# A change to a kernel

A Trainium2 kernel in raw Bass. Each change is traced through the code before it is run; then its result is given, and at the end why.

## The inputs

From the reference program:

~~~python
D_MODEL = 1024
BATCH = 1
SEQ = 512
DEPTH = 2
CTX_LEN = 256
GRID_W = 64
N_MIXERS = 4
GROUP_W = D_MODEL // N_MIXERS
D_MIX = GROUP_W * N_MIXERS
HEAD_DIM = 64
HG_DK = 64
HG_DV = 64
HG_HEADS = GROUP_W // HG_DV
HG_CHUNK = 64
GA_HEADS = GROUP_W // HEAD_DIM
GA_KV = GA_HEADS // 2
DF_V = 64
DF_QK = DF_V // 2
DF_HEADS = GROUP_W // DF_V
WN_HEADS = GROUP_W // HEAD_DIM
WN_KV = WN_HEADS // 2
WINDOW = 128
Q_BLOCK = 128
ROPE_THETA = 10000.0
LN_EPS = 1e-5
RMS_EPS = 1e-6
IN_WIDTHS = (
    HG_HEADS * HG_DK, HG_HEADS * HG_DV, HG_HEADS * HG_DK, HG_HEADS * HG_DK,
    GA_HEADS * HEAD_DIM, GA_KV * HEAD_DIM, GA_KV * HEAD_DIM,
    DF_HEADS * 2 * DF_QK, DF_HEADS * 2 * DF_QK, DF_HEADS * DF_V,
    WN_HEADS * HEAD_DIM, WN_KV * HEAD_DIM, WN_KV * HEAD_DIM,
    D_MIX,
)
IN_WIDTH = sum(IN_WIDTHS)
SPLIT_AT = tuple(int(v) for v in np.cumsum(IN_WIDTHS)[:-1])
DEPTH_2 = 1
MIX_W = D_MODEL // N_MIXERS
N_Q_HEADS = MIX_W // HEAD_DIM
N_KV_HEADS = 2
GMLP_GROUPS = 4
def setup_inputs(seed=0):
    out = dict(first_inputs(seed))
    for name, value in second_inputs(seed + 1).items():
        if name != "x":
            out[name + "_2"] = value
    return out
def setup_inputs(seed=0):
    import zlib
    import numpy as np
    out = dict(_drawn_inputs(seed))
    spreads = {}
    factors = {'ctx': 2.81,
     'b_ada': 4.551,
     'hg_lb_logits': 8.0,
     'hg_norm_g': 23.847,
     'ga_q_norm_g': 27.336,
     'ga_k_norm_g': 26.377,
     'df_lambda': 5.825,
     'df_subln_g': 35.593,
     'wn_sink': 64.0}
    for name, (base, spread) in spreads.items():
        noise = np.random.default_rng([zlib.crc32(name.encode()), seed]).standard_normal(out[name].shape)
        drawn = base * np.exp(spread * noise) if base else spread * noise
        out[name] = __import__('jax').numpy.asarray(drawn.astype(out[name].dtype))
    for name, factor in factors.items():
        out[name] = (out[name] * factor).astype(out[name].dtype)
    return out
~~~

## The kernel

This version passes the check below. Parts that the changes do not touch are left out, as marked.

~~~python
import math
from contextlib import ExitStack
import numpy as np
import concourse.bass as bass
from concourse import mybir
from concourse.alu_op_type import AluOpType as ALU
F32 = mybir.dt.float32
U8 = mybir.dt.uint8
I32 = mybir.dt.int32
F32R = mybir.dt.float32r
ACT = mybir.ActivationFunctionType
AX = mybir.AxisListType.X
P = 128
D = 1024
KT = D // P
SEQ, CTX = 512, 256
TOK = SEQ + CTX
LT, CT = SEQ // P, CTX // P
TT = LT + CT
DEPTH = 2
GRID_W = 64
HD = 64
DQ = 32
NH, NKV = 4, 2
IN_W = 3840
C_AQ, C_AI, C_FF, C_FB, C_B, C_C, C_CV, C_D, C_G = 0, 256, 512, 768, 1024, 1536, 2048, 2304, 2816
# ... lines 27 to 36 left out
ARENA = 50632
LOG_FLOOR = 1e-19
N_LEVELS = 9
FIRST_STATE = 7
FM2 = (768, 896, 1548, 1804, 1676, 1932, 2316, 2572, 2444, 2700, 2060, 2188)
N1, N2, BS, CB, CW, SW, BG = 0, 8, 16, 20, 22, 84, 90
BRANCHES = ("cmp", "sel", "win")
# ... lines 44 to 58 left out
    def at(self, *name):
        assert name in self.value or not self.counted, name
        return self.sem, self.value.get(name, 1)
    def now(self):
        return self.sem, self.count
# ... lines 64 to 73 left out
    def at(self, *name):
        assert name in self.value or not self.counted, name
        return self.sem, self.value.get(name, 1)
    def now(self):
        return self.sem, self.count
class Weights:
# ... lines 80 to 82 left out
    def add(self, key, source, dims, split=False):
# ... lines 84 to 90 left out
    def view(self, *key):
        return self.view_of(self.place[key])
# ... lines 93 to 97 left out
def alongside(main, n_main, filler, n_filler):
    done = 0
    for i, _ in enumerate(main):
        while done * n_main < (i + 1) * n_filler:
            if next(filler, None) is None:
                break
            done += 1
    for _ in filler:
        pass
def run(stream):
    for _ in stream:
        pass
def bc(ap, axis, shape):
    return ap.unsqueeze(axis).to_broadcast(shape)
# ... lines 112 to 117 left out
def list_weights(ring, a):
    def rows(key, w, c0, n, per=2):
        v = w.rearrange("(k p) n -> p k n", p=P)
        for i in range(KT // per):
            ring.add(key + (i,), v[:, per * i:per * i + per, c0:c0 + n], (per, n))
    def cols(key, w, c0, split=False):
        v = w.rearrange("(k p) n -> p k n", p=P)
        ring.add(key, v[:, :, c0:c0 + P], (KT, P), split)
    def wide(key, w, k):
        ring.add(key, w[k * P:(k + 1) * P, :].rearrange("p (k n) -> p k n", k=1), (1, D), True)
    for n in range(4):
        rows(("ada", 0, n), a["w_ada"][0], 512 * n, 512)
# ... lines 130 to 144 stand in the diff
            for l_, n in later_ada(l):
                rows(("ada", l_, n), a["w_ada"][l_], 512 * n, 512)
# ... lines 147 to 173 left out
def build(nc, a, out):
    ctx = ExitStack()
    with ctx:
        def sem(name):
            return ctx.enter_context(nc.semaphore(name))
        base = ctx.enter_context(nc.sbuf_tensor("arena", [P, ARENA], F32))
# ... lines 180 to 202 left out
        at = 0
# ... lines 204 to 208 left out
        R_HT, R_WORK, R_V, R_G, R_QK, R_RING, R_TMP = regions
        def tile(name, shape, dt=F32):
            return ctx.enter_context(nc.sbuf_tensor(name, [P] + shape, dt))
        ident = tile("ident", [P])
        level_mask = tile("level_mask", [7, P], U8)
# ... lines 214 to 225 left out
        lam_rows, lam = tile("lam_rows", [4, DQ]), tile("lam", [8])
        rec_all, rec_c = tile("rec_all", [3, TT, NH]), tile("rec_c", [TT, NH, 2])
        stats_n = tile("stats_n", [3, TT * NH])
        psum = ctx.enter_context(nc.psum_tensor("psum", [P, 8, 512], F32))
        psum_flat = psum[:].rearrange("p b n -> p (b n)")
        def bank(b):
            return psum[:, b, :]
        slots = [R_RING.cut(SLOT) for _ in range(N_SLOTS)]
        ring = Weights(slots, [sem(f"weights_{i}") for i in range(N_SLOTS)])
# ... lines 235 to 237 left out
        h_t = R_HT.cut(KT, TOK)
        gated = R_G.cut(TT, D)
        q_b, q_c, q_d = R_QK.cut(TT, 256), R_QK.cut(TT, 256), R_QK.cut(TT, 256)
# ... lines 241 to 243 left out
        raw = [R_TMP.cut(512), R_TMP.cut(512)]
# ... lines 245 to 250 left out
        att = R_WORK.cut(2, TT, P)
# ... lines 252 to 254 left out
        q_s, kf_s, kb_s, o_a = R_WORK.cut(TOK), R_WORK.cut(TOK), R_WORK.cut(TOK), R_WORK.cut(TT, 256)
# ... lines 256 to 332 left out
        x_stored, out_stored, block2_loaded = loads("x_stored"), loads("out_stored"), loads("block2_loaded")
        stage_ended = steps("stage_ended")
        mm_done, turn_done = steps("products_by_pe"), steps("transposes_by_pe")
        scan_mm, att_mm = steps("scan_products_by_pe"), steps("attention_products_by_pe")
        setup_act, setup_dve = steps("setup_by_act"), steps("setup_by_dve")
        ada_act, ada_dve = steps("ada_rows_by_act"), steps("ada_columns_by_dve")
        h_act, h_dve = steps("modulated_by_act"), steps("modulated_by_dve")
        rows_act, rows_dve, rows_pool = steps("rows_read_by_act"), steps("heads_by_dve"), steps("context_queries_by_pool")
        keys_act = steps("keys_turned_by_act")
        scan_act, scan_dve, scan_pool = steps("scan_by_act"), steps("scan_by_dve"), steps("scan_cleared_by_pool")
        lam_act, lam_dve = steps("lambda_by_act"), steps("lambda_by_dve")
# ... lines 344 to 349 left out
        gate_act = steps("gate_rows_by_act")
# ... lines 351 to 365 left out
        def last_q_of(l):
            return TT if l < DEPTH - 1 else LT
# ... lines 368 to 371 left out
        def scan_groups(l):
            return 4 if l < DEPTH - 1 else 2
# ... lines 374 to 376 left out
            uses = [("level", level, g) for level in range(-1, FIRST_STATE) for g in range(scan_groups(l))]
# ... lines 378 to 383 left out
        def state_terms(l, j):
            terms = [(e_s[FIRST_STATE % 2][:, 0, j * P:(j + 1) * P], states[:, STATE_AT["pair"] + (j ^ 1), :])]
            if j < LT:
                terms.append((e_s[(FIRST_STATE + 1) % 2][:, 0, j * P:(j + 1) * P], states[:, STATE_AT["half"] + (1 - j // 2), :]))
                for d in range(2):
# ... lines 389 to 395 stand in the diff
        def raw_turn(l, tag, m):
            return {"b": 0, "c": TT, "d": 2 * TT}[tag] + m
        def raw_user(l, n):
            tag = "bcd"[n // TT]
            return l, tag, n % TT
        LAST_BLOCK = {"q": 1, "ng": 0}
        def product_ready(tag, l, m, last):
            if m == last:
                return mm_done.at("weights", ring.number(tag, l, LAST_BLOCK.get(tag, KT // 2 - 1)))
            return mm_done.at("tile", tag, l, m)
        def keys_ready(tag, l, m):
            if m < LT or HEADS[tag][3]:
                return rows_dve.at("k", tag, l, m)
            return rows_act.at("raw", tag, l, m)
        def placed(tag, q):
            if tag == "c":
                return q.rearrange("p (i g d) -> p i g d", i=2, g=2)
            return q.rearrange("p (g i d) -> p i g d", i=2, g=2)
        def in_groups(rows):
            return rows.rearrange("p (i g d) -> p i g d", i=2, g=2)
        def attention_steps(l):
            out_ = []
            if l == 2:
                for m in range(LT):
                    for kind in BRANCHES:
                        for e in range(2):
                            out_.append((kind, m, e))
                return out_
            for kind in "cbd":
                for m in range(last_q_of(l)):
                    for e in range(4 if kind == "c" else 2):
                        out_.append((kind, m, e))
            return out_
# ... lines 429 to 436 left out
        def columns(kind, m):
            if kind == "cmp":
                return 0, N_CMP
            lo_tile, hi_tile = window(kind, m)
            return (0, hi_tile * P) if kind in BRANCHES else (SEQ - (hi_tile - lo_tile) * P, TOK)
        def blocks_of(kind, m):
            lo_tile, hi_tile = window(kind, m)
# ... lines 444 to 532 left out
        def tensor_program(pe):
            free = {}
            def bank_free(b, steps_value):
                free[b] = steps_value
            def open_bank(b):
                for s, v in free.pop(b, []):
                    pe.wait_ge(s, v)
            def stage_end(n):
                pe.drain().then_inc(stage_ended(("pe", n)), 1)
                pe.wait_ge(stage_ended.sem, 3 * n)
                free.clear()
# ... lines 544 to 582 left out
            def product_pieces(tag, l, m, b, lhs, last, first):
                for k in range(KT):
                    if first and k % 2 == 0:
                        pe.wait_ge(*ring.landed(tag, l, k // 2))
                    mm = pe.matmul(bank(b), lhs[:, k, m * P:(m + 1) * P], ring.view(tag, l, k // 2)[:, k % 2, :], start=k == 0, stop=k == KT - 1)
                    if last and k % 2:
                        mm.then_inc(mm_done(("weights", ring.number(tag, l, k // 2))), 1)
                    if k == KT - 1 and not last:
                        mm.then_inc(mm_done(("tile", tag, l, m)), 1)
                    if k % 2:
                        yield True
            def scan_inputs(l, t):
                for name, s, t0, t1 in hg_tiles(l):
# ... lines 596 to 607 stand in the diff
                    for g in range(0, scan_groups(l), 2):
                        for hh in range(2):
                            open_bank(banks["level", level, g + hh])
                        lo_tile, hi_tile = group_tiles(g)
                        for j in range(lo_tile, hi_tile):
                            for hh in range(2):
                                rows, cols = slice(64 * hh, 64 * hh + 64), slice(j * P, (j + 1) * P)
                                at_j = (j - lo_tile) * P
                                mm = pe.matmul(bank(banks["level", level, g + hh])[:, at_j:at_j + P], keys[rows, cols], queries[rows, cols], start=True, stop=True)
                                if j == hi_tile - 1:
                                    mm.then_inc(scan_mm(("level", l, t, level, g + hh)), 1)
                        for hh in range(2):
                            bank_free(banks["level", level, g + hh], [evacuated(g + hh)])
# ... lines 621 to 636 left out
                pe.wait_ge(*scan_act.at("ln", l, t))
                pe.wait_ge(*scan_dve.at("k", l, t))
                level_mm(-1, e_s[1][:, 1], q_s, lambda g: scan_act.at("base", l, t, g))
                yield True
                yield True
# ... lines 642 to 648 stand in the diff
                    lo_tile, hi_tile = group_tiles(2 * g)
                    turn_rows_of(e_s[FIRST_STATE % 2][:, 1], range(lo_tile, hi_tile), ("pair", g))
                yield True
                pe.wait_ge(*scan_dve.at("e", l, t, FIRST_STATE + 1))
                turn_rows_of(e_s[(FIRST_STATE + 1) % 2][:, 1], range(LT), ("half",))
                pe.wait_ge(*rows_act.at("row", "ai", l, TT - 1))
                for g in range(scan_groups(l) // 2):
                    lo_tile, hi_tile = group_tiles(2 * g)
                    make_states(("pair", g), [[(ROWS_AT["pair"] + j, j)] for j in range(lo_tile, hi_tile)])
                yield True
                pe.wait_ge(*scan_dve.at("context", l, t))
                turn_rows_of([e_k[:, d, c * P:(c + 1) * P] for d in range(2) for c in range(CT)], range(2 * CT), ("context",))
                make_states(("half",), [[(ROWS_AT["half"] + 2 * i + j, 2 * i + j) for j in range(2)] for i in range(2)])
# ... lines 662 to 668 stand in the diff
                    open_bank(b)
                    for n, (q_, state) in enumerate(state_terms(l, j)):
# ... lines 671 to 673 left out
                    mm.then_inc(scan_mm(("o", l, t, j)), 1)
                    bank_free(b, [scan_act.at("o", l, t, j)])
                yield True
            def turn_keys(l, tag, m):
                n_q, n_k, d, _ = HEADS[tag]
# ... lines 679 to 681 left out
                pe.wait_ge(*keys_ready(tag, l, m))
                transposes(raw[i][:, n_q * d:(n_q + n_k) * d], n_k * d // P, b).then_inc(turn_done(("k", tag, l, m)), 1)
                bank_free(b, [keys_act.at("k", tag, l, m)])
            def stream(l, t):
                tiles = stream_tiles(t)
                for p, (tag, m) in enumerate(tiles):
# ... lines 688 to 706 stand in the diff
                kind, m, e = attention_steps(l)[k]
                n = tile_number(l, k)
                b = banks["q", n]
                q = {"b": q_b, "c": q_c, "d": q_d}.get(kind, q_2)[:, m, :]
# ... lines 711 to 717 left out
            def scores(l, k):
                kind, m, e = attention_steps(l)[k]
                n = tile_number(l, k)
                lo_tile, hi_tile = window(kind, m)
# ... lines 722 to 778 left out
            def attend(l):
                steps_, banks = attention_steps(l), turn_banks(l)
                prepare(l, 0, banks)
                for i in range(len(steps_) + 4):
                    if i + 2 < len(steps_) and steps_[i + 2][2] == 0:
                        prepare(l, i + 2, banks)
                    if i < len(steps_):
                        scores(l, i)
                    turns = turns_of(l, i - 2) if 0 <= i - 2 < len(steps_) else []
                    if turns:
                        turn_weights(l, i - 2, turns[0:2], banks)
                    if 0 <= i - 3 < len(steps_):
                        sum_values(l, i - 3)
                    if turns:
                        turn_weights(l, i - 2, turns[2:], banks)
                    if 0 <= i - 4 < len(steps_) and steps_[i - 4][2] == last_e(steps_[i - 4][0]):
                        turn_heads(l, i - 4, banks)
                    yield True
# ... lines 797 to 804 left out
            def layer_end(l):
# ... lines 806 to 829 left out
                if l < DEPTH - 1:
                    pe.wait_ge(*tail_dve.at("z", l, last_q - 1))
# ... lines 832 to 847 stand in the diff
                        b = turned_bank(which, m, half)
                        open_bank(b)
                        pe.wait_ge(*rms_act.at("row", which, m))
                        transposes(raw[half], 4, b).then_inc(turn_done(("xn", which, m, half)), 1)
# ... lines 852 to 861 left out
            def product_rows_2(tag, m):
                b, rows = m % 2, slice(m * P, (m + 1) * P)
                per = SLOT // WIDTH[tag]
                for k in range(KT):
# ... lines 866 to 872 left out
                    else:
# ... lines 874 to 877 left out
                        dst = bank(b)[:, 0:WIDTH[tag]]
# ... lines 879 to 1054 left out
            pe.wait_ge(*constants.at("all"))
            pe.transpose(bank(0)[:, 0:72], stage[0:72, :], ident[0:72, 0:72]).then_inc(turn_done(("cols_a",)), 1)
            bank_free(0, [setup_act.at("cols_a")])
            run(ada([(0, n) for n in range(4)]))
# ... lines 1059 to 1071 stand in the diff
        for m in range(LT):
            LATER_2.append((4 + m + m // 2, 1, "mix", m))
# ... lines 1074 to 1079 left out
        def scalar_program(act):
            def copy(dst, src):
                return act.activation(dst, src, ACT.Copy)
            def stage_end(n):
                act.drain().then_inc(stage_ended(("act", n)), 1)
                act.wait_ge(stage_ended.sem, 3 * n)
# ... lines 1086 to 1095 left out
            def modulate(l, m):
                act.wait_ge(*turn_done.at("x", l, m, 0))
                if l > 0:
                    act.wait_ge(*product_ready("out1", l - 1, m, last_q_of(l - 1) - 1))
                v, b = 0 if m < LT else 1, 4 + (2 * m) % 4
                for j in range(4):
                    x = act.activation(h_t[:, j, m * P:(m + 1) * P], bank(b)[:, j * P:(j + 1) * P], ACT.Identity,
# ... lines 1103 to 1112 stand in the diff
                banks = scan_banks(l)
                def exps(level):
                    h, n = 1 << level, TOK if level < 8 else SEQ
                    E = e_s[level % 2]
# ... lines 1117 to 1124 left out
                        act.wait_ge(*scan_mm.at("level", l, t, level - 2, scan_groups(l) - 1))
# ... lines 1126 to 1138 left out
                for g in range(scan_groups(l)):
                    lo_tile, hi_tile = group_tiles(g)
                    act.wait_ge(*scan_mm.at("level", l, t, -1, g))
                    copy(att[:, g % 2, lo_tile:hi_tile, :],
                         bank(banks["level", -1, g])[:, 0:(hi_tile - lo_tile) * P].rearrange("p (j n) -> p j n", n=P)).then_inc(scan_act(("base", l, t, g)), 1)
# ... lines 1144 to 1146 left out
                for level in range(FIRST_STATE + 1):
                    exps(level + 1)
                    if level == FIRST_STATE:
                        act.wait_ge(*scan_pool.at("states", l, t))
                        for g in range(scan_groups(l) // 2):
                            lo_tile, hi_tile = group_tiles(2 * g)
# ... lines 1153 to 1158 left out
                for g in range(scan_groups(l) // 2):
                    lo_tile, hi_tile = group_tiles(2 * g)
# ... lines 1161 to 1171 left out
            def turn_keys(l, tag, m):
                n_q, n_k, d, _ = HEADS[tag]
# ... lines 1174 to 1178 left out
            def stream(l, t):
                tiles = stream_tiles(t)
                for p, (tag, m) in enumerate(tiles):
                    if p >= 2 and tiles[p - 2][0] in HEADS:
                        turn_keys(l, *tiles[p - 2])
                    ps = bank(m % 2)
                    act.wait_ge(*product_ready(tag, l, m, TT - 1))
                    if tag in ("ai", "cv"):
                        copy((v_a if tag == "ai" else v_c)[:, m, :], ps[:, 0:256]).then_inc(rows_act(("row", tag, l, m)), 1)
                    else:
                        n_q, n_k, d, _ = HEADS[tag]
                        n = (n_q + n_k) * d
                        c0 = 0 if m < last_q_of(l) else n_q * d
                        i = raw_turn(l, tag, m)
                        if i >= 2 and i % (2 * TT) >= 2:
                            before = raw_user(l, i - 2)
                            act.wait_ge(*turn_done.at("k", before[1], l, before[2]))
                            if before[2] >= LT and before[2] < last_q_of(l):
                                act.wait_ge(*rows_pool.at("q", before[1], l, before[2]))
                        x = copy(raw[i % 2][:, c0:n], ps[:, c0:n])
                        if tag != "c":
                            x.then_inc(rows_act(("raw", tag, l, m)), 1)
                            x = copy((v_b if tag == "b" else v_d)[:, m, :], ps[:, n:512])
                            x.then_inc(rows_act(("row", tag, l, m)), 1)
# ... lines 1203 to 1218 stand in the diff
                kind, m, e = attention_steps(l)[k]
# ... lines 1220 to 1254 left out
            def attend(l):
                steps_, banks = attention_steps(l), turn_banks(l)
                prepare(l, 0, banks)
                for i in range(len(steps_) + 4):
                    if i + 2 < len(steps_) and steps_[i + 2][2] == 0:
                        prepare(l, i + 2, banks)
                    turns = []
                    if 0 <= i - 2 < len(steps_):
                        turns = [x for x in turns_of(l, i - 2) if by_act(steps_[i - 2][0], *x)]
                        read_turned(l, i - 2, turns[0:1], banks)
                    if i < len(steps_):
                        exps(l, i)
                    if turns:
                        read_turned(l, i - 2, turns[1:], banks)
                    if 0 <= i - 3 < len(steps_) and steps_[i - 3][2] == last_e(steps_[i - 3][0]):
                        read_heads(l, i - 3)
                    yield True
# ... lines 1272 to 1276 left out
            def layer_end(l):
# ... lines 1278 to 1292 left out
                if l < DEPTH - 1:
# ... lines 1294 to 1312 stand in the diff
                if block_before_2(j) is not None:
                    act.wait_ge(*mm_done.at("weights", ring.number(*block_before_2(j))))
                copy(parts_2(key)[0], ring.view(*key)).then_inc(hi_act((key,)), 1)
# ... lines 1316 to 1509 left out
            act.activation(sm[:, 1:3, :], sm[:, 1:3, :], ACT.Exp).then_inc(setup_act(("exp",)), 1)
            run(ada([(0, n) for n in range(4)]))
# ... lines 1512 to 1524 stand in the diff
        def vector_program(dve):
            def stage_end(n):
                dve.drain().then_inc(stage_ended(("dve", n)), 1)
                dve.wait_ge(stage_ended.sem, 3 * n)
            def rstd(v, scale, eps, r, tmp, job, name=None):
                dve.tensor_scalar(v, v, scale, eps, ALU.mult, ALU.add).then_inc(job(), 1)
# ... lines 1531 to 1556 left out
            def ada(parts_):
                for l, n in parts_:
# ... lines 1559 to 1561 left out
                    sums = ada_t[:, l, 4 * n:4 * n + 4, :]
# ... lines 1563 to 1569 left out
            def modulate(l, m):
# ... lines 1571 to 1574 left out
                for j in range(4):
                    k = 4 + j
                    x = dve.tensor_scalar(h_t[:, k, m * P:(m + 1) * P], bank(b)[:, j * P:(j + 1) * P], ada_t[:, l, 8 + k, v:v + 1], ada_t[:, l, k, v:v + 1], ALU.mult, ALU.add)
                x.then_inc(h_dve(("h", l, m)), 1)
            def scan_inputs(l, t):
                tiles = hg_tiles(l)
# ... lines 1581 to 1587 stand in the diff
                    dve.wait_ge(*scan_dve.now())
                    dve.tensor_scalar(k[:, t0:t1], f_s[:, d, t0:t1], -1.0, 1.0, ALU.mult, ALU.add).then_inc(scan_dve(), 1)
                    names = [("inputs", l, t)] if (name, s) == ("b", 1) else []
                    dve.tensor_scalar(f_s[:, d, t0:t1], f_s[:, d, t0:t1], LOG_FLOOR, None, ALU.max).then_inc(scan_dve(*names), 1)
            def scan(l, t):
                banks = scan_banks(l)
                nq = TOK if l < DEPTH - 1 else SEQ
                def decays(level):
                    h, n = 1 << level, TOK if level < 8 else SEQ
                    E = e_s[level % 2]
# ... lines 1598 to 1606 left out
                    dve.tensor_tensor(sb[:, :, 0], sb[:, :, 0], sb[:, :, 1, 0:1].to_broadcast([P, w, h]), ALU.add).then_inc(scan_dve(("update", l, t, level)), 1)
# ... lines 1608 to 1610 left out
                dve.wait_ge(*scan_dve.now())
                dve.tensor_tensor(e_s[1][:, 1, 0:nq], kf_s[:, 0:nq], kb_s[:, 0:nq], ALU.add).then_inc(scan_dve(("k", l, t)), 1)
                yield True
                decays(0)
                yield True
# ... lines 1616 to 1631 stand in the diff
                dve.tensor_tensor(e_k[:, 1, :], e_k[:, 1, :], kb_s[:, SEQ:TOK], ALU.mult).then_inc(scan_dve(), 1)
                dve.tensor_tensor(e_q, e_q, bc(q_s[:, 0:SEQ], 1, [P, 2, SEQ]), ALU.mult).then_inc(scan_dve(("context", l, t)), 1)
# ... lines 1634 to 1636 left out
            def head_rows(l, tag, m):
# ... lines 1638 to 1641 left out
                nq, nk = n_q * d, n_k * d
                n = nq + nk
                c0 = 0 if has_q else nq
                q_dst = {"b": q_b, "c": q_c, "d": q_d}[tag][:, m, :]
# ... lines 1646 to 1662 left out
                if m < LT:
# ... lines 1664 to 1675 left out
                    dve.tensor_tensor(placed(tag, q_dst), in_groups(t_cos[:, 0:nq]), in_groups(t_sin[:, 0:nq]), ALU.add).then_inc(job(), 1)
                    dve.tensor_tensor(r[:, nq:n], t_cos[:, nq:n], t_sin[:, nq:n], ALU.add).then_inc(job(("k", tag, l, m)), 1)
            def stream(l, t):
                for tag, m in stream_tiles(t):
# ... lines 1680 to 1687 stand in the diff
            def settle(l, k):
                kind, m, e = attention_steps(l)[k]
# ... lines 1690 to 1892 left out
            def layer(l):
                lam_init = 0.8 - 0.6 * math.exp(-0.3 * l)
                dve.wait_ge(*gains.at("all", l))
                dve.tensor_scalar(neg_sinks[:], sinks[:], -1.0, None, ALU.mult).then_inc(lam_dve(), 1)
# ... lines 1897 to 1917 stand in the diff
                dve.wait_ge(*hi_act.at(key))
                dve.tensor_tensor(lo, ring.view(*key), hi.bitcast(F32), ALU.subtract).then_inc(lo_dve((key,)), 1)
# ... lines 1920 to 1988 left out
                        dve.tensor_tensor(z_pad[:, c, CONV_K - 1:], z_pad[:, c, CONV_K - 1:], ca, ALU.mult).then_inc(fm_dve(("gated", i)), 1)
# ... lines 1990 to 1992 left out
                        dve.tensor_tensor(s_pad[:, c, SCONV_K - 1:], s_pad[:, c, SCONV_K - 1:], ps, ALU.mult).then_inc(fm_dve(("gated", i), ("read", i)), 1)
# ... lines 1994 to 2151 left out
            dve.tensor_scalar(lb1m[:], lb[:], -1.0, 1.0, ALU.mult, ALU.add).then_inc(setup_dve(("lb",)), 1)
            run(ada([(0, n) for n in range(4)]))
# ... lines 2154 to 2166 stand in the diff
            def load(dst, src, group, *names):
                pool.dma_start(dst, src).then_inc(group(*names), 16)
            def stage_wait(n):
                pool.wait_ge(stage_ended.sem, 3 * n)
            def fetch(m):
                load(stage_x[m], x_in[m] if m < LT else ctx_in[m - LT], x_loads[m], (m,))
            def load_block_2():
# ... lines 2174 to 2186 left out
                for i, name in enumerate(("gmlp_ln_g_2", "gmlp_ln_b_2", "conf_ln_g_2", "conf_ln_b_2")):
                    load(ln_rows[:, i, :], spread(a[name][0], 256), block2_loaded)
                load(ws, a["gmlp_ws_2"][0].rearrange("g t s -> t g s"), block2_loaded)
# ... lines 2190 to 2215 stand in the diff
                else:
                    pool.wait_ge(*x_stored.at("all"))
# ... lines 2218 to 2223 stand in the diff
                        pool.dma_start(x_scratch[m], z[:, m, :]).then_inc(x_stored(*([("all",)] if m == LT - 1 else [])), 16)
                    pool.wait_ge(*x_stored.at("all"))
# ... lines 2226 to 2233 stand in the diff
                             (low_mask[:], a["c_low"]), (up_mask[:], a["c_up"])):
                load(dst, src, constants)
            load(stage[0:8, :], a["c"].rearrange("b (k p) -> (b k) p", p=P), constants)
            load(stage[8:16, :], a["c_ctx"].rearrange("(k p) -> k p", p=P), constants)
            load(stage[16:24, :], a["hg_lb_logits"].rearrange("l d (t p) -> (l d t) p", p=P), constants)
# ... lines 2239 to 2245 stand in the diff
            for x in (z_pad[:, :, 0:CONV_K - 1], s_pad[:, :, 0:SCONV_K - 1]):
# ... lines 2247 to 2278 left out
def shape_constants():
# ... lines 2280 to 2288 left out
    row, col = (t // GRID_W).astype(f), (t % GRID_W).astype(f)
# ... lines 2290 to 2318 left out
~~~

## The check

Each version is built for the chip and then run in the instruction-level simulator with its race detector on. The run must end, and the outputs must be finite and agree with the reference within bounds. A version can fail by a data race, a semaphore race, a deadlock, NaN or inf, wrong values, a read of memory that it has not written, or a refusal by the build. The simulator fills memory that was never written with NaN and refuses most reads of bytes that still belong to an earlier tile. The race detector takes semaphore waits and drains, with what follows from them, as order. Queue order serves between TensorE's matmuls and transposes, except in the row-tile case below; on another engine it does not order a compute instruction's write after an earlier compute instruction's read, whatever the distance. It also counts as data races, when nothing orders them, two engines on one PSUM bank and 32-partition quadrant, reads included; two matmuls from different row tiles of one tiling mode into one bank and quadrant; and two Pool instructions in which different Q7 cores both read or both write the same 16 partitions, the cores being counted from each operand's start partition. A wait on an engine's compute instruction covers its earlier compute instructions. Most reads of SBUF or PSUM bytes last written under another tensor's name are refused, padding included.

## Change 1, to the kernel above

~~~diff
--- before.py
+++ after.py
@@ -130,15 +130,15 @@
     for l in range(DEPTH):
         w = a["w_in"][l]
         for t in range(2):
+            tag, c = (("b", C_B), ("d", C_D))[t]
+            rows((tag, l), w, c, 512)
             for name, c in (("q", C_AQ), ("f", C_FF), ("b", C_FB)):
                 cols(("hg", l, t, name), w, c + P * t)
             if t == 0:
                 rows(("ai", l), w, C_AI, 256)
-                rows(("b", l), w, C_B, 512)
                 rows(("c", l), w, C_C, 512)
             else:
                 rows(("cv", l), w, C_CV, 256)
-                rows(("d", l), w, C_D, 512)
         rows(("g0", l), w, C_G, 512)
         rows(("g1", l), w, C_G + 512, 512)
         if l < DEPTH - 1:
@@ -389,7 +389,12 @@
                     terms.append((e_q[:, d, j * P:(j + 1) * P], states[:, STATE_AT["context"] + d, :]))
             return terms
         def stream_tiles(t):
-            return [(tag, m) for tag in (("ai", "b", "c") if t == 0 else ("cv", "d")) for m in range(TT)]
+            return [(tag, m) for tag in (("b", "ai", "c") if t == 0 else ("d", "cv")) for m in range(TT)]
+        AHEAD = TT
+        def beside_steps(l, t):
+            return 2 * TT + 2 if t == 0 else TT + 4 * last_q_of(l)
+        def feature_bank(name, s):
+            return 6 + s if name == "q" else s
         HEADS = {"b": (NH, NKV, HD, True), "c": (8, 8, DQ, False), "d": (NH, NKV, HD, False)}
         WIDTH = {"ai": 256, "b": 512, "c": 512, "cv": 256, "d": 512, "g0": 512, "g1": 512, "out0": 512, "out1": 512,
                  "gmlp": 512, "q": 256, "kv": 512, "ng": P}
@@ -596,12 +601,13 @@
                     if s == 0:
                         pe.wait_ge(*ring.landed("hg", l, t, name))
                     last = (name, s) not in [(x[0], x[1] - 1) for x in hg_tiles(l)]
-                    open_bank(s)
+                    b = feature_bank(name, s)
+                    open_bank(b)
                     for k in range(KT):
-                        mm = pe.matmul(bank(s)[:, 0:t1 - t0], ring.view("hg", l, t, name)[:, k, :], h_t[:, k, t0:t1], start=k == 0, stop=k == KT - 1)
+                        mm = pe.matmul(bank(b)[:, 0:t1 - t0], ring.view("hg", l, t, name)[:, k, :], h_t[:, k, t0:t1], start=k == 0, stop=k == KT - 1)
                     names = [("hg", l, t, name, s)] + ([("weights", ring.number("hg", l, t, name))] if last else [])
                     mm.then_inc(mm_done(*names), 1)
-                    bank_free(s, [scan_dve.at("q", l, t, s) if name == "q" else scan_act.at(name, l, t, s)])
+                    bank_free(b, [scan_dve.at("q", l, t, s) if name == "q" else scan_act.at(name, l, t, s)])
             def scan(l, t):
                 banks = scan_banks(l)
                 def level_mm(level, keys, queries, evacuated):
@@ -642,7 +648,7 @@
                 for level in range(FIRST_STATE):
                     E = e_s[level % 2]
                     pe.wait_ge(*scan_dve.at("e", l, t, level))
-                    level_mm(level, E[:, 1], E[:, 0], lambda g: scan_dve.at("level", l, t, level, g))
+                    level_mm(level, E[:, 1], E[:, 0], lambda g: scan_dve.at("level", l, t, level, g - g % 2, g - g % 2 + 1))
                     yield True
                 pe.wait_ge(*scan_dve.at("e", l, t, FIRST_STATE))
                 for g in range(scan_groups(l) // 2):
@@ -662,7 +668,7 @@
                 yield True
                 make_states(("context",), [[(ROWS_AT["context"] + CT * d + c, LT + c) for c in range(CT)] for d in range(2)])
                 yield True
-                pe.wait_ge(*scan_dve.at("level", l, t, FIRST_STATE - 1, scan_groups(l) - 1))
+                pe.wait_ge(*scan_dve.at("level", l, t, FIRST_STATE - 1, scan_groups(l) - 2, scan_groups(l) - 1))
                 pe.wait_ge(*scan_act.at("state", l, t, "context"))
                 for j in range(last_q_of(l)):
                     b = banks["o", j]
@@ -688,19 +694,26 @@
                     b = m % 2
                     open_bank(b)
                     c0 = 256 if tag in HEADS and m >= last_q_of(l) else 0
+                    if tag == "b":
+                        pe.wait_ge(*h_act.at("h", l, m))
+                        pe.wait_ge(*h_dve.at("h", l, m))
                     product_tile(tag, l, m, b, h_t, KT, m == TT - 1, c0, WIDTH[tag], m == 0)
                     bank_free(b, [rows_act.at("row", tag, l, m)])
                     if p >= 2 and tiles[p - 2][0] in HEADS:
                         turn_keys(l, *tiles[p - 2])
                     yield True
-                for tag, m in tiles[-2:]:
+                for tag, m in tiles[-2:] if t == 0 else []:
                     turn_keys(l, tag, m)
+                if t == 1:
+                    yield from gate(l, 0)
+            def gate(l, n):
+                tag = "g%d" % n
+                for m in range(last_q_of(l)):
+                    open_bank(0)
+                    yield from product_pieces(tag, l, m, 0, h_t, m == last_q_of(l) - 1, m == 0)
+                    bank_free(0, [gate_act.at("row", tag, l, m)])
             def gate_and_ada(l):
-                for tag in ("g0", "g1"):
-                    for m in range(last_q_of(l)):
-                        open_bank(0)
-                        yield from product_pieces(tag, l, m, 0, h_t, m == last_q_of(l) - 1, m == 0)
-                        bank_free(0, [gate_act.at("row", tag, l, m)])
+                yield from gate(l, 1)
                 if l < DEPTH - 1:
                     yield from ada(later_ada(l))
             def prepare(l, k, banks):
@@ -832,16 +845,16 @@
                     modulate(l + 1, last_q - 1, z[:, last_q - 1, :])
             def layer(l):
                 for t in range(2):
+                    beside = stream(l, t)
+                    for _ in range(AHEAD):
+                        next(beside)
                     scan_inputs(l, t)
-                    beside = stream(l, t)
                     next(beside)
-                    alongside(scan(l, t), 14, beside, 20 if t == 0 else 13)
-                    stage_end(2 + 4 * l + t)
-                alongside(attend(l), len(attention_steps(l)) + 4, gate_and_ada(l), 8 * last_q_of(l) + (16 if l < DEPTH - 1 else 0))
-                stage_end(4 + 4 * l)
+                    alongside(scan(l, t), 14, beside, beside_steps(l, t))
+                    stage_end(1 + 3 * l + t)
+                alongside(attend(l), len(attention_steps(l)) + 4, gate_and_ada(l), 4 * last_q_of(l) + (16 if l < DEPTH - 1 else 0))
+                stage_end(3 + 3 * l)
                 layer_end(l)
-                if l < DEPTH - 1:
-                    stage_end(5 + 4 * l)
             def rms_turned(which):
                 for m in range(LT):
                     for half in range(2):
@@ -1059,13 +1072,12 @@
             for m in range(TT):
                 pe.wait_ge(*x_loads[m].at(m))
                 modulate(0, m, stage_x[m])
-            stage_end(1)
             layer(0)
             layer(1)
             block_2_inputs()
-            stage_end(9)
+            stage_end(7)
             attend_2()
-            stage_end(10)
+            stage_end(8)
             mixing()
             hidden_layer()
         LATER_2 = []
@@ -1103,10 +1115,12 @@
                                        bias=ada_t[:, l, j, v:v + 1], scale=ada_t[:, l, 8 + j, v:v + 1])
                 x.then_inc(h_act(("h", l, m)), 1)
             def scan_inputs(l, t):
+                if l and t == 0:
+                    act.wait_ge(*x_stored.at("all"))
                 for name, s, t0, t1 in hg_tiles(l):
                     act.wait_ge(*mm_done.at("hg", l, t, name, s))
                     dst = q_s[:, t0:t1] if name == "q" else f_s[:, 0 if name == "f" else 1, t0:t1]
-                    act.activation(dst, bank(s)[:, 0:t1 - t0], ACT.Sigmoid).then_inc(scan_act((name, l, t, s)), 1)
+                    act.activation(dst, bank(feature_bank(name, s))[:, 0:t1 - t0], ACT.Sigmoid).then_inc(scan_act((name, l, t, s)), 1)
                 act.wait_ge(*scan_dve.at("inputs", l, t))
                 act.activation(f_s[:], f_s[:], ACT.Ln).then_inc(scan_act(("ln", l, t)), 1)
             def scan(l, t):
@@ -1203,16 +1217,20 @@
                         else:
                             x.then_inc(rows_act(("raw", tag, l, m), ("row", tag, l, m)), 1)
                     yield True
-                for tag, m in tiles[-2:]:
+                for tag, m in tiles[-2:] if t == 0 else []:
                     turn_keys(l, tag, m)
+                if t == 1:
+                    yield from gate(l, 0)
+            def gate(l, n):
+                tag = "g%d" % n
+                for m in range(last_q_of(l)):
+                    for _ in range(3):
+                        yield True
+                    act.wait_ge(*product_ready(tag, l, m, last_q_of(l) - 1))
+                    copy(gated[:, m, 512 * n:512 * n + 512], bank(0)).then_inc(gate_act(("row", tag, l, m)), 1)
+                    yield True
             def gate_and_ada(l):
-                for n, tag in enumerate(("g0", "g1")):
-                    for m in range(last_q_of(l)):
-                        for _ in range(3):
-                            yield True
-                        act.wait_ge(*product_ready(tag, l, m, last_q_of(l) - 1))
-                        copy(gated[:, m, 512 * n:512 * n + 512], bank(0)).then_inc(gate_act(("row", tag, l, m)), 1)
-                        yield True
+                yield from gate(l, 1)
                 if l < DEPTH - 1:
                     yield from ada(later_ada(l))
             def prepare(l, k, banks):
@@ -1294,19 +1312,20 @@
                     for m in range(last_q):
                         modulate(l + 1, m)
             def layer(l):
-                act.wait_ge(*lam_dve.at("sums", l))
-                act.activation(lam[:, 2:4], lam[:, 0:2], ACT.Exp).then_inc(lam_act(("exp", l)), 1)
                 for t in range(2):
+                    beside = stream(l, t)
+                    for _ in range(AHEAD):
+                        next(beside)
                     scan_inputs(l, t)
-                    beside = stream(l, t)
+                    if t == 0:
+                        act.wait_ge(*lam_dve.at("sums", l))
+                        act.activation(lam[:, 2:4], lam[:, 0:2], ACT.Exp).then_inc(lam_act(("exp", l)), 1)
                     next(beside)
-                    alongside(scan(l, t), 14, beside, 20 if t == 0 else 13)
-                    stage_end(2 + 4 * l + t)
-                alongside(attend(l), len(attention_steps(l)) + 4, gate_and_ada(l), 8 * last_q_of(l) + (16 if l < DEPTH - 1 else 0))
-                stage_end(4 + 4 * l)
+                    alongside(scan(l, t), 14, beside, beside_steps(l, t))
+                    stage_end(1 + 3 * l + t)
+                alongside(attend(l), len(attention_steps(l)) + 4, gate_and_ada(l), 4 * last_q_of(l) + (16 if l < DEPTH - 1 else 0))
+                stage_end(3 + 3 * l)
                 layer_end(l)
-                if l < DEPTH - 1:
-                    stage_end(5 + 4 * l)
             def split_input_2(j):
                 key = SPLIT_2[j]
                 act.wait_ge(*ring.landed(*key))
@@ -1512,13 +1531,12 @@
             act.wait_ge(*ada_dve.at("scale", 0))
             for m in range(TT):
                 modulate(0, m)
-            stage_end(1)
             layer(0)
             layer(1)
             block_2_inputs()
-            stage_end(9)
+            stage_end(7)
             attend_2()
-            stage_end(10)
+            stage_end(8)
             mixing()
             hidden_layer()
         FM_C = {2: 0, 3: 0, 4: 1, 5: 1, 6: 0, 7: 0, 8: 1, 9: 1, 10: 0, 11: 1}
@@ -1581,7 +1599,7 @@
                 for name, s, t0, t1 in tiles:
                     dve.wait_ge(*scan_act.at(name, l, t, s))
                     if name == "q":
-                        dve.tensor_tensor(q_s[:, t0:t1], q_s[:, t0:t1], bank(s)[:, 0:t1 - t0], ALU.mult).then_inc(scan_dve(("q", l, t, s)), 1)
+                        dve.tensor_tensor(q_s[:, t0:t1], q_s[:, t0:t1], bank(feature_bank(name, s))[:, 0:t1 - t0], ALU.mult).then_inc(scan_dve(("q", l, t, s)), 1)
                         continue
                     d, k = (0, kf_s) if name == "f" else (1, kb_s)
                     dve.tensor_scalar(f_s[:, d, t0:t1], f_s[:, d, t0:t1], lb1m[:, l, d, t:t + 1], lb[:, l, d, t:t + 1], ALU.mult, ALU.add).then_inc(scan_dve(), 1)
@@ -1616,16 +1634,17 @@
                 for level in range(N_LEVELS):
                     if level < N_LEVELS - 1:
                         decays(level + 1)
-                    for g in range(scan_groups(l) if level < FIRST_STATE else 0):
+                    for g in range(0, scan_groups(l) if level < FIRST_STATE else 0, 2):
                         lo_tile, hi_tile = group_tiles(g)
-                        n = hi_tile - lo_tile
-                        dve.wait_ge(*scan_mm.at("level", l, t, level, g))
+                        n, b = hi_tile - lo_tile, banks["level", level, g]
+                        dve.wait_ge(*scan_mm.at("level", l, t, level, g + 1))
                         if level == 0:
-                            dve.wait_ge(*scan_act.at("base", l, t, g))
+                            dve.wait_ge(*scan_act.at("base", l, t, g + 1))
                         else:
-                            dve.wait_ge(*scan_dve.at("level", l, t, level - 1, g))
-                        dve.copy_predicated(att[:, g % 2, lo_tile:hi_tile, :], bc(level_mask[:, level, :], 1, [P, n, P]),
-                                            bank(banks["level", level, g])[:, 0:n * P].rearrange("p (j n) -> p j n", n=P)).then_inc(scan_dve(("level", l, t, level, g)), 1)
+                            dve.wait_ge(*scan_dve.at("level", l, t, level - 1, g, g + 1))
+                        mask = level_mask[:, level, :].unsqueeze(1).unsqueeze(1).to_broadcast([P, 2, n, P])
+                        dve.copy_predicated(att[:, :, lo_tile:hi_tile, :], mask,
+                                            psum[:, b:b + 2, 0:n * P].rearrange("p h (j n) -> p h j n", n=P)).then_inc(scan_dve(("level", l, t, level, g, g + 1)), 1)
                     yield True
                 dve.wait_ge(*scan_act.at("e context", l, t))
                 dve.tensor_tensor(e_k[:, 0, :], e_k[:, 0, :], kf_s[:, SEQ:TOK], ALU.mult).then_inc(scan_dve(), 1)
@@ -1680,8 +1699,10 @@
                     if tag in HEADS:
                         head_rows(l, tag, m)
                     yield True
+                for _ in range(4 * last_q_of(l) if t == 1 else 0):
+                    yield True
             def gate_and_ada(l):
-                for _ in range(8 * last_q_of(l)):
+                for _ in range(4 * last_q_of(l)):
                     yield True
                 if l < DEPTH - 1:
                     yield from ada(later_ada(l))
@@ -1897,21 +1918,22 @@
                 dve.tensor_tensor(lam_rows[:, 0::2, :], lam_rows[:, 0::2, :], lam_rows[:, 1::2, :], ALU.mult).then_inc(lam_dve(), 1)
                 dve.wait_ge(*lam_dve.now())
                 dve.reduce_sum(lam[:, 0:2], lam_rows[:, 0::2, :], AX).then_inc(lam_dve(("sums", l)), 1)
-                dve.wait_ge(*lam_act.at("exp", l))
-                dve.tensor_tensor(lam[:, 4:5], lam[:, 3:4], lam[:, 2:3], ALU.subtract).then_inc(lam_dve(), 1)
-                dve.wait_ge(*lam_dve.now())
-                dve.tensor_scalar(lam[:, 5:6], lam[:, 4:5], -lam_init, None, ALU.add).then_inc(lam_dve(("lam", l)), 1)
                 for t in range(2):
+                    beside = stream(l, t)
+                    for _ in range(AHEAD):
+                        next(beside)
                     scan_inputs(l, t)
-                    beside = stream(l, t)
                     next(beside)
-                    alongside(scan(l, t), 14, beside, 20 if t == 0 else 13)
-                    stage_end(2 + 4 * l + t)
-                alongside(attend(l), len(attention_steps(l)) + 4, gate_and_ada(l), 8 * last_q_of(l) + (16 if l < DEPTH - 1 else 0))
-                stage_end(4 + 4 * l)
+                    alongside(scan(l, t), 14, beside, beside_steps(l, t))
+                    if t == 0:
+                        dve.wait_ge(*lam_act.at("exp", l))
+                        dve.tensor_tensor(lam[:, 4:5], lam[:, 3:4], lam[:, 2:3], ALU.subtract).then_inc(lam_dve(), 1)
+                        dve.wait_ge(*lam_dve.now())
+                        dve.tensor_scalar(lam[:, 5:6], lam[:, 4:5], -lam_init, None, ALU.add).then_inc(lam_dve(("lam", l)), 1)
+                    stage_end(1 + 3 * l + t)
+                alongside(attend(l), len(attention_steps(l)) + 4, gate_and_ada(l), 4 * last_q_of(l) + (16 if l < DEPTH - 1 else 0))
+                stage_end(3 + 3 * l)
                 layer_end(l)
-                if l < DEPTH - 1:
-                    stage_end(5 + 4 * l)
             def split_input_2(j):
                 key = SPLIT_2[j]
                 hi, lo = parts_2(key)
@@ -2154,13 +2176,12 @@
             dve.wait_ge(*ada_dve.now())
             for m in range(TT):
                 modulate(0, m)
-            stage_end(1)
             layer(0)
             layer(1)
             block_2_inputs()
-            stage_end(9)
+            stage_end(7)
             attend_2()
-            stage_end(10)
+            stage_end(8)
             mixing()
             hidden_layer()
         def pool_program(pool):
@@ -2190,26 +2211,31 @@
                 load(tri, a["c_tri"], block2_loaded)
                 load(cmp_mask, a["c_cmp_mask"], block2_loaded)
                 load(cmp_valid, a["c_cmp_valid"], block2_loaded, ("all",))
-            def layer(l):
+            def load_gains(l):
                 for h in range(NH + NKV):
                     load(gain_b[:, h * HD:(h + 1) * HD], spread(a["ga_q_norm_g" if h < NH else "ga_k_norm_g"][l], HD), gains)
                 load(gain_hg[:], spread(a["hg_norm_g"][l], HD), gains)
                 load(gain_df[:], spread(a["df_subln_g"][l], HD), gains)
                 load(sinks[:], spread(a["wn_sink"][l], NH), gains)
                 load(lam_rows[:].rearrange("p a b -> p (a b)"), spread(a["df_lambda"][l].rearrange("a b -> (a b)"), 4 * DQ), gains, ("all", l))
+            def copy_queries(l, tiles):
+                for tag, m in tiles:
+                    if tag in HEADS and LT <= m < last_q_of(l):
+                        nq = HEADS[tag][0] * HEADS[tag][2]
+                        q_dst = {"b": q_b, "c": q_c, "d": q_d}[tag][:, m, :]
+                        pool.wait_ge(*rows_act.at("raw", tag, l, m))
+                        pool.wait_ge(*keys_ready(tag, l, m))
+                        pool.tensor_copy(placed(tag, q_dst), in_groups(raw[raw_turn(l, tag, m) % 2][:, 0:nq])).then_inc(rows_pool(("q", tag, l, m)), 1)
+            def layer(l):
                 for t in range(2):
+                    tiles = stream_tiles(t)
+                    copy_queries(l, tiles[0:AHEAD])
                     pool.wait_ge(*scan_act.at("ln", l, t))
                     pool.memset(r_s[:], 0.0).then_inc(scan_pool(("r", l, t)), 1)
                     pool.memset(states, 0.0).then_inc(scan_pool(("states", l, t)), 1)
-                    for tag, m in stream_tiles(t):
-                        if tag in HEADS and LT <= m < last_q_of(l):
-                            nq = HEADS[tag][0] * HEADS[tag][2]
-                            q_dst = {"b": q_b, "c": q_c, "d": q_d}[tag][:, m, :]
-                            pool.wait_ge(*rows_act.at("raw", tag, l, m))
-                            pool.wait_ge(*keys_ready(tag, l, m))
-                            pool.tensor_copy(placed(tag, q_dst), in_groups(raw[raw_turn(l, tag, m) % 2][:, 0:nq])).then_inc(rows_pool(("q", tag, l, m)), 1)
-                    stage_wait(2 + 4 * l + t)
-                stage_wait(4 + 4 * l)
+                    copy_queries(l, tiles[AHEAD:])
+                    stage_wait(1 + 3 * l + t)
+                stage_wait(3 + 3 * l)
                 if l == 0:
                     load(xs[:, 0:LT, :], a["x"][0].rearrange("(m p) d -> p m d", p=P), residual)
                     load(xs[:, LT:TT, :], a["ctx"][0].rearrange("(m p) d -> p m d", p=P), residual)
@@ -2218,6 +2244,8 @@
                     load(xs[:, 0:LT, :], a["x_scratch"][0:SEQ].rearrange("(m p) d -> p m d", p=P), residual)
                 load(ln_g, spread(a["ln_g"][l], D), residual)
                 load(ln_b, spread(a["ln_b"][l], D), residual, ("all", l))
+                if l < DEPTH - 1:
+                    load_gains(l + 1)
                 if l == 0:
                     for m in range(LT):
                         pool.wait_ge(*tail_dve.at("z", l, m))
@@ -2226,8 +2254,6 @@
                 else:
                     pool.wait_ge(*gy_dve.at("y", l, LT - 1))
                     load_block_2()
-                if l < DEPTH - 1:
-                    stage_wait(5 + 4 * l)
             for dst, src in ((ident[:], a["c_ident"]), (levels_wide, a["c_levels"]),
                              (cos64[:], a["c_cos64"]), (sin64[:], a["c_sin64"]),
                              (cos32[:], a["c_cos32"]), (sin32[:], a["c_sin32"]),
@@ -2239,7 +2265,7 @@
             load(stage[24:72, :], a["b_ada"].rearrange("l (j p) -> (l j) p", p=P), constants, ("all",))
             for m in range(TT):
                 fetch(m)
-            stage_wait(1)
+            load_gains(0)
             layer(0)
             layer(1)
             pool.wait_ge(*tail_dve.at("z", DEPTH - 1, LT - 1))
~~~

### Trace

1. Hunks in order.
- `list_weights`: "b" and "d" blocks move ahead of the "hg" columns; ring order.
- `stream_tiles`: order b, ai, c and d, cv. New `AHEAD` = 6, `beside_steps`, `feature_bank` (q goes to bank 6+s).
- PE `scan_inputs`: bank `b`.
- PE `scan`, two hunks: paired "level" names.
- PE `stream`: "h" waits for tag b; trailing `turn_keys` only at t=0; g0 inside the t=1 stream, bank 0.
- PE `layer` and main: six tiles before `scan_inputs`; old stages 1 and 5+4l removed; renumbering.
- ACT `scan_inputs`: wait on `x_stored`; bank.
- ACT `stream`, `gate`, `layer`, main: as PE; lam Exp moved.
- DVE `scan_inputs`: bank. DVE `scan`: one `copy_predicated` over banks b, b+1.
- DVE `stream`, `gate_and_ada`, `layer`, main: yields, lam tail moved, stages.
- Pool: `load_gains`, `copy_queries`, stage waits; `gains`, `gain_b`, `sinks`, `lam_rows`.

2. Stage counts. Layer 0 ends stages 1, 2, 3; layer 1 ends 4, 5, 6; then 7, 8. All three engines use the same numbers, thresholds 3n, and Pool's `stage_wait(1 + 3 * l + t)` and `stage_wait(3 + 3 * l)` match. Pool waits inside block 2 (old 9, 10) would be in left-out lines.

3. Step counts. At t=0: 18 tiles, 7 consumed, 11 left against `beside_steps` 14. At t=1, l=0: 12 tiles plus 24 gate yields, 29 left against 6+24=30. The old 20 and 13 stood against 17 and 11 left, so the constant was already a pacing figure; `alongside` drains the rest. PE yields 4 times per gate tile (`if k % 2`), ACT 3+1, DVE `4 * last_q_of(l)`. The three engines stay aligned.

4. Ring order against use. PE at t=0 consumes b, hg q/f/b, ai, c; at t=1 d, hg, cv, g0; then g1 and ada. The list now reads b, hg, ai, c, d, hg, cv, g0, g1, ada. Use follows the list, so slot release cannot invert.

5. Trailing `turn_keys`. At t=1 the tiles are d0..d5, cv0..cv5. d4 and d5 sit at p=4, 5 and are turned at p=6, 7 by `tiles[p - 2][0] in HEADS`. At t=0, b4 and b5 are turned at p=6, 7 and c4, c5 by the tail. Every head tile is turned once.

6. `raw` reuse with ai between b and c. c0 has i=6, `raw_user(l, 4)` = b4. ACT waits `turn_done("k","b",l,4)`, issued by PE at p=6, and `rows_pool("q","b",l,4)`. Pool issues that copy in `copy_queries(l, tiles[0:AHEAD])` before its wait on "ln", and it needs only raw and k of b4, produced before `scan_inputs`. d0 and d1 (i=12, 13) skip the wait and follow stage 1+3l. b0 of layer 1 (i=0) skips it too, and its order against `layer_end` uses of R_TMP lies in left-out lines.

7. Banks 0 and 1. Before, "q" used bank s, read by ACT and then DVE, with `bank_free` on the DVE name. Now f and b use banks 0, 1, freed by `scan_act`, and `open_bank` first pops `rows_act("row", b, l, 4 or 5)`. p=6 opens bank 0 after `scan_act`. Gate tile 0 opens bank 0 after cv4's row copy. The last g0 tile is covered by the stage drain before `free.clear()`.

8. Banks 6, 7 without old stage 1. Does the q product overwrite what `modulate` still reads? ACT reads `4 + (2 * m) % 4`, that is 4 or 6; DVE's bank is left out. PE has passed `h_act.at("h", l, 5)` and `h_dve.at("h", l, 5)` at b5, and a wait covers earlier instructions of that engine, so all modulate reads are done. The same waits order every read of `h_t` by `scan_inputs`. The banks of `turn_keys` and `scan_banks` are left out; `open_bank(b)` and `bank_free(b, ...)` use the new `b`, so any user going through `free` stays ordered.

9. Paired `copy_predicated`. For g=0, groups 0 and 1 share `group_tiles(0)` on PE. The wait on `scan_mm(..., g + 1)` covers g, as matmuls complete in order per the Trainium skill, "TensorE: Matmul & The Clock Gate". Names are `("level", l, t, level, g, g+1)`; PE asks `g - g % 2, g - g % 2 + 1`, giving (0,1) or (2,3), and the last wait gives (2,3) for l=0 and (0,1) for l=1. They match. Only one input is PSUM. Whether `banks["level", level, g+1]` equals b+1 for each level is decided in left-out `scan_banks`. The mask has two zero-step dims and a 3-dim free pattern; the Trainium skill does not say that this instruction limits that.

10. lam. DVE "sums", ACT Exp after its t=0 `scan_inputs`, DVE tail after scan t=0. ACT's wait needs only DVE's first instructions of the layer. Layer 1's Exp write follows layer 0's DVE read by stages 1 to 3, with no cycle.

11. Gains. `load_gains(0)` follows the fetches; DVE waits `gains.at("all", l)` at the head of `layer`, before `head_rows`. `load_gains(1)` is issued after `stage_wait(3)` only, while `layer_end(0)` runs. Before, it followed stage 5. `sinks` and `lam_rows` are read ahead of stage 3. Do `gain_hg` or `gain_df` get read in `layer_end`, which has a "gy" step? Those lines are left out, so the question stays open. `gains` counts two groups that are separated by DVE's first wait and stage 3.

12. Arena overlaps once stage 5+4l is gone. Layer 1's first six tiles write `raw`, `v_b`, `q_b` and key buffers before any wait on `x_stored`. Pool's store reads `z` and waits `x_stored.at("all")`; only ACT's `scan_inputs` has the new wait, covering `q_s` and `f_s` in R_WORK, and DVE follows through `scan_act`. `z` tiles 4, 5 are read by PE transposes, covered through "h". If `z` lies in R_V, R_QK or R_TMP, the b tiles can race with its store; the cuts are left out. The same applies to `stage_x` in layer 0: ACT copies b0 after its modulate of tile 5, which waited `turn_done("x", 0, 5, 0)`, half 0 only; PE's b0 product follows all transposes in queue order and ACT waits on it.

13. `gated` written during t=1. The g0 copy now writes `gated[:, m, 0:512]` in R_G while scan t=1 runs. Does a scan buffer (`e_s`, `f_s`, `states`, `r_s`, `e_k`) share R_G? The printed cuts put `att`, `q_s`, `kf_s`, `kb_s`, `o_a` in R_WORK; the rest are left out. With 50632 words and regions reused by phase, sharing is possible but not shown.

14. Weighing. No printed line gives a certain fault: counts, names, ring order and bank handover close. The open risks, by first meeting: bank adjacency in step 9, the R_G overlap in step 13, the gains reload in step 11, the layer boundary in step 12. The riskiest new access is layer 1's early writes beside the store of `z`, closed for R_WORK by `act.wait_ge(*x_stored.at("all"))`. A pass is forecast, with a data race the likeliest alternative.

Verdict before the run: it passes the check (chance of passing: 52 in 100).

### Result

The version failed with a data race.

~~~text
RaceCondition: Single-core race (core 0)
WRITE(arena) without proper synchronization with prior op READ(arena) which is Pool instruction #37, but this WRITE is only synchronized with Pool instructions through #36.
Prior Instruction I-17553 :  PL TensorCopy wait:S[rows_read_by_act]>=23 out=[dt.float32@arena_set+36608:[[50632, 128], [1, 256]]] in=[dt.float32@arena_set+47872:[[50632, 128], [1, 256]]]  update:S[context_queries_by_pool]++1
Current Instruction I-9935 : ACT Activation wait:S[products_by_pe]>=50 out=[dt.float32@arena_set+47872:[[50632, 128], [1, 384]]] in=[dt.float32@psum_set:[[4096, 128], [1, 384]], 0, 1, 0] func=ActivationFunctionType.Copy  update:S[rows_read_by_act]++1
~~~

## Trying a fix

The earlier READ is Pool's query copy, and the WRITE is ACT's copy into `raw[0]`. With `rows_act` counts of 12 after b and 18 after ai, 23 is c4, raw turn 10. ACT's width of 384 fits b or d. It is d0, turn 12, which reuses `raw[0]` but fails `i % (2 * TT) >= 2`, so it skips `rows_pool`. Stage 1 counts only PE, ACT and DVE, not Pool. ACT's wait on Pool's "states" for t=0, likely #36, stops just before c4, #37. Moving d ahead of cv in `stream_tiles` and ahead of `scan_inputs` in `layer` put d0 ahead of the t=1 Pool waits. Turn 13 has the same gap against c5. ACT must wait for both copies, so the guard at the reuse is the narrow place. Layer 1's turns 0 and 1 follow ACT's t=1 "states" wait, which covers Pool's d4 and d5.

~~~diff
--- before.py
+++ after.py
@@ -1205,5 +1205,5 @@
                         c0 = 0 if m < last_q_of(l) else n_q * d
                         i = raw_turn(l, tag, m)
-                        if i >= 2 and i % (2 * TT) >= 2:
+                        if i >= 2:
                             before = raw_user(l, i - 2)
                             act.wait_ge(*turn_done.at("k", before[1], l, before[2]))
~~~

For d0 and d1, `raw_user` gives c4 and c5, so ACT now waits for their key turns and, in layer 0, their Pool copies. The turns precede PE's stage 1 and the copies need only earlier ACT rows, so no cycle arises. Layer 1 skips the Pool wait because `last_q_of` is 4. No count changes. A second race may still be hidden at the layer boundary, in `gated`, or in the early gains reload, where the region cuts are left out. Chance of passing: 66 in 100.

The patched version passed the check.

The run confirms that the one changed guard closes the reported race; the patched version was not run on a chip. It cures the fault and keeps the change. A late c4 or c5 copy can now hold back d0 or d1; the key-turn waits repeat the stage barrier. "need only earlier ACT rows" is too narrow: these copies also stand behind Pool's "ln" wait. A Pool `drain().then_inc` in the stage count, made after the copies, would also serve if every threshold were raised to match.

## Why change 1 failed

The rule, from the check: a write needs a wait that reaches an earlier reader on another engine, here one on an engine outside the barrier. Before the change d0 came after `scan_inputs` and six cv tiles, likely covered by a left-out wait on the t=1 `scan_pool` memsets. The Trainium skill, "Trainium Architecture — The Big Picture", says engines synchronize only through semaphores, so a late Pool copy would corrupt `q_c` on a chip (not run).

The trace in hindsight. Step 6 reached the place and closed it wrongly: "d0 and d1 (i=12, 13) skip the wait and follow stage 1+3l." It took the barrier to cover every reader of `raw`. Step 2 quoted "thresholds 3n" without noting that Pool's `stage_wait` adds nothing to the count. Listing the readers of `raw[0]` at i=10 gives PE's transpose, which is drained, and Pool's copy in `copy_queries(l, tiles[AHEAD:])`, which nothing before d0 waits on.

Step 14's "No printed line gives a certain fault" is therefore false, and its ranking of layer 1's early writes as "the riskiest new access" missed the write of d0 in layer 0. The counts of steps 3 and 5 hold on recount. The open questions of steps 9, 11, 12 and 13 concern lines that the patched version keeps, and the check raised nothing there.

To carry over. When a write that skips its buffer-reuse wait is moved to just after a stage barrier, list every earlier compute reader of the buffer and check that each reader's engine, after that read, increments the barrier on a drain, as PE, ACT and DVE do here. For an engine that only waits on it, as Pool does here, the writer needs some other wait that reaches the read, on that engine's own semaphore or through another engine that has waited on it.
